# A change to a kernel

A Trainium2 kernel in Tile for eight cores. Each change is traced through the code before it is run; then its result is given, and at the end why.

## The inputs

From the reference program:

~~~python
D_MODEL = 1024
BATCH = 1
SEQ = 512
DEPTH = 1
EPS = 1e-6
POOL_WINDOWS = (2, 4, 8, 16)
POOL_GROUP = D_MODEL // 8
POOL_WIDTH = len(POOL_WINDOWS) * POOL_GROUP
DIL_PAIRS = ((128, 1), (512, 4), (2048, 16))
DIL_HEADS_PER_GROUP = 4
DIL_HEADS = len(DIL_PAIRS) * DIL_HEADS_PER_GROUP
DIL_HEAD_DIM = 64
DIL_QKV_WIDTH = DIL_HEADS * DIL_HEAD_DIM
DIL_OUT_WIDTH = DIL_HEADS_PER_GROUP * DIL_HEAD_DIM
REL_BUCKETS = 32
REL_MAX_DIST = 2048
SB_HEADS = 4
SB_HEAD_DIM = 128
SB_WIDTH = SB_HEADS * SB_HEAD_DIM
SB_BLOCK = 128
S5_WIDTH = D_MODEL // 2
S5_CH = 16
S5_GROUPS = S5_WIDTH // S5_CH
S5_STATE = 64
FFN_HIDDEN = ((8 * D_MODEL + 3 * 256 - 1) // (3 * 256)) * 256
N_BRANCHES = 4
IN_WIDTH = POOL_WIDTH + 3 * DIL_QKV_WIDTH + 3 * SB_WIDTH + S5_WIDTH
BRANCH_WIDTHS = (POOL_WIDTH, DIL_OUT_WIDTH, SB_WIDTH, S5_WIDTH)
BRANCH_WIDTH = sum(BRANCH_WIDTHS)
kernel_name = 'hybrid_gated_mixer_trunk'
~~~

The reference program's inputs, by name, type and shape, before any split over the cores:

~~~text
x: bfloat16 [1, 512, 1024]
attn_norm_g: bfloat16 [1, 1024]
w_in: bfloat16 [1, 1024, 4864]
pool_w: bfloat16 [1, 4, 128, 128]
pool_scale: bfloat16 [1, 512]
rel_bias: bfloat16 [32, 12]
s5_a_re: bfloat16 [1, 32, 64]
s5_a_im: bfloat16 [1, 32, 64]
s5_log_dt: bfloat16 [1, 32]
s5_b_re: bfloat16 [1, 32, 64, 16]
s5_b_im: bfloat16 [1, 32, 64, 16]
s5_c_re: bfloat16 [1, 32, 16, 64]
s5_c_im: bfloat16 [1, 32, 16, 64]
s5_d: bfloat16 [1, 512]
s5_w_glu: bfloat16 [1, 512, 1024]
w_branch: bfloat16 [1, 1792, 1024]
w_gate: bfloat16 [1, 4, 1024, 1024]
w_out: bfloat16 [1, 1024, 1024]
ffn_norm_g: bfloat16 [1, 1024]
w_up: bfloat16 [1, 1024, 5632]
w_down: bfloat16 [1, 2816, 1024]
final_norm_g: bfloat16 [1024]
~~~

## The kernel

This version passes the check below. Parts that the changes do not touch are left out, as marked.

~~~python
import math
import numpy as np
import ml_dtypes
from concourse import mybir, bass
from concourse.ap import AP
BF = mybir.dt.bfloat16
F32 = mybir.dt.float32
A = mybir.AluOpType
ACT = mybir.ActivationFunctionType
AX = mybir.AxisListType
RSQ = mybir.ActivationFunctionType.Abs_reciprocal_sqrt
RG = [list(range(8))]
PAIR = ("core_a", "core_b")
ALL8 = ("core_a", "core_b", "hbm")
POOL_W = (2, 4, 8, 16)
NEG = -1.0e30
def input_shard_spec():
    return {
        "pool_w": (None, PAIR, None, None),
        "pool_scale": (None, PAIR),
        "s5_a_re": (None, ALL8, None),
        "s5_a_im": (None, ALL8, None),
# ... lines 23 to 33 left out
def _bucket(dist):
    exact = 16
    df = np.maximum(dist, 1).astype(np.float32)
    large = exact + (np.log(df / np.float32(exact)) / np.float32(math.log(2048 / exact)) * np.float32(16)).astype(np.int32)
    large = np.minimum(large, 31)
    return np.where(dist < exact, dist, large)
# ... lines 40 to 62 left out
    ident = np.eye(128, dtype=np.float32)
# ... lines 64 to 84 left out
    sel = np.zeros((128, 5, 64), np.float32)
# ... lines 86 to 88 left out
        for fq in range(4):
            sel[p, fq, (p % 16) * 4 + fq] = 1.0
    return cid, band.reshape(8 * 128, 1024).astype(bf), mask.reshape(2 * 128, 1024).astype(bf), sel.reshape(128, 320).astype(bf)
def kernel(tc, ins, outs):
    nc = tc.nc
    V, G, S, T, D = nc.vector, nc.gpsimd, nc.scalar, nc.tensor, nc.sync
# ... lines 95 to 100 left out
    with tc.sbuf_pool(name="sb", bufs=1) as sb, tc.psum_pool(name="psum", bufs=8) as pp, \
            tc.tile_pool(name="dram", bufs=1, space=bass.MemoryType.DRAM) as dp:
# ... lines 103 to 106 left out
        def ps(dt=F32):
            return pp.tile([128, 512 if dt == F32 else 1024], dt, name="ps")
        def st(shape, dt, name, tag=None, bufs=None):
            kw = {}
            if tag:
                kw["tag"] = tag
            if bufs:
                kw["bufs"] = bufs
            return sb.tile(shape, dt, name=name, **kw)
        def sm(shape, dt=F32, tag=None, bufs=None):
            _n[0] += 1
            return st(shape, dt, f"sm{_n[0]}", tag, bufs)
        def scr():
            _n[0] += 1
            return sb.tile([128, 520], F32, name=f"scr{_n[0]}", tag="scr", bufs=4)
# ... lines 122 to 126 left out
        ev_m = st([128, 2, 8, 256], BF, "ev_m")
        ev_x1 = st([128, 2, 8, 256], BF, "ev_x1")
        ev_ss = st([8, 2, 256], F32, "ev_ss")
        ev_p = st([128, 2, 2, 1024], BF, "ev_p")
# ... lines 131 to 136 left out
        D.dma_start(out=x[0][:], in_=xin[:, 0, :])
        D.dma_start(out=x[1][:], in_=xin[:, 1, :])
        D.dma_start(out=cid[:, 0:128], in_=c_id[:, 0:128])
        D.dma_start(out=x[2][:], in_=xin[:, 2, :])
        D.dma_start(out=g_attn[:], in_=ins["attn_norm_g"][0].rearrange("(p k) -> p k", k=8))
        D.dma_start(out=x[3][:], in_=xin[:, 3, :])
        ident, anti, iota, pairb = [cid[:, i * 128:(i + 1) * 128] for i in range(4)]
# ... lines 144 to 147 left out
        G.dma_start(out=prm[:, 2:4], in_=ins["s5_a_im"][0].rearrange("(j g) p -> (g p) j", g=2))
        G.dma_start(out=prm[:, 0:2], in_=ins["s5_a_re"][0].rearrange("(j g) p -> (g p) j", g=2))
        win = ins["w_in"][0].rearrange("(p k) c -> p k c", k=8)
        wA = st([128, 8, 2, 64], BF, "wA")
        D.dma_start(out=wA[:, :, 1, :], in_=win[:, :, bass.ds(4352 + pid * 64, 64)])
        D.dma_start(out=wA[:, :, 0, :], in_=win[:, :, bass.ds(1280 + pr * 64, 64)])
        bri = st([128, 2, 2, 16], BF, "bri")
        D.dma_start(out=bri[:, 0], in_=ins["s5_b_re"][0].rearrange("(j g) p c -> (g p) j c", g=2))
        D.dma_start(out=bri[:, 1], in_=ins["s5_b_im"][0].rearrange("(j g) p c -> (g p) j c", g=2))
        D.dma_start(out=cid[:, 128:512], in_=c_id[:, 128:512])
# ... lines 158 to 161 left out
        D.dma_start(out=relc[0:32, :], in_=ins["rel_bias"].rearrange("b (g h) -> b g h", h=4)[:, :, bass.ds(pr, 1)])
        oh = st([33, 9 * 256], BF, "oh", "ohp0")
        D.dma_start(out=oh[:], in_=c_oh[:, :])
        D.dma_start(out=wC[:, :, 2, :], in_=win[:, :, bass.ds(512 + 2 * 256 + pr * 64, 64)])
# ... lines 166 to 169 left out
        D.dma_start(out=wD[:], in_=win[:, :, bass.ds(2816 + pr * 128, 128)])
        wB = st([128, 8, 128], BF, "wB", "wbo")
        D.dma_start(out=wB[:], in_=win[:, :, bass.ds(3328 + pr * 128, 128)])
        wV = st([128, 8, 448], BF, "wV", "wvd")
        D.dma_start(out=wV[:, :, 0:64], in_=win[:, :, bass.ds(2048 + pr * 64, 64)])
        fd = dp.tile([18, 128], BF, name="fd")
# ... lines 176 to 178 left out
        bbz = sm([128, 4, 2, 2, 64], BF)
        cc16 = sm([128, 5, 2, 2, 32], BF)
        c1z = st([128, 256], BF, "c1z")
        lp = sm([128, 5, 2, 2])
        hre, him = sm([128, 2, 130], BF), sm([128, 2, 130], BF)
        kT = st([128, 4, 64], BF, "kT")
        onescol = st([128, 1], BF, "onescol")
        ones8 = st([8, 128], F32, "ones8")
        ones128 = st([128, 128], BF, "ones128")
        epsc, nhalf, neg1, ebase = [cst[:, i:i + 1] for i in range(4)]
# ... lines 189 to 195 left out
        dt_, pf = sm([128, 2]), sm([128, 6])
        def xh(k, lo=0, n=256):
            return xT[:, k, bass.ds(hf * 256 + lo, n)]
        def proj(wsl, rhs, n, m0=0, m1=128):
            p = ps()
            for k in range(8):
                T.matmul(p[m0:m1, 0:n], lhsT=wsl(k), rhs=rhs(k), start=(k == 0), stop=(k == 7))
            return p
        xa = lambda k: xT[:, k, :]
        def rst(lo, hi):
            S.activation(rsx[:, lo:hi], ssx[:, lo:hi], RSQ, bias=epsc)
        def dgm(r):
            V.tensor_scalar(out=dg[:, r], in0=ident, scalar1=rsx[:, r:r + 1], scalar2=None, op0=A.mult)
        def xtr(r):
            pt = [ps(), ps()]
            xv = x[r][:].rearrange("p (q k) -> p k q", k=8)
            for k in range(8):
                T.matmul(pt[k // 4][:, (k % 4) * 128:(k % 4 + 1) * 128], lhsT=xv[:, k, :], rhs=dg[:, r], start=True, stop=True, skip_group_check=True)
            return pt
        def xev_v(r, pt, hh):
            V.tensor_tensor(out=xT[:, 4 * hh:4 * hh + 4, r * 128:(r + 1) * 128], in0=pt[hh][:].rearrange("p (k q) -> p k q", k=4),
                            in1=g_attn[:, 4 * hh:4 * hh + 4].unsqueeze(2).to_broadcast([128, 4, 128]), op=A.mult)
        gaf = st([128, 8], F32, "gaf")
        def xev_a(r, pt, hh):
            for k in range(4):
                S.activation(xT[:, 4 * hh + k, r * 128:(r + 1) * 128], pt[hh][:, k * 128:(k + 1) * 128], ACT.Copy, scale=gaf[:, 4 * hh + k:4 * hh + k + 1])
        with tc.manual_schedule(engines={mybir.EngineType.DVE, mybir.EngineType.PE, mybir.EngineType.Activation, mybir.EngineType.Pool}):
            S.preload_act_table_set("abs_reciprocal_sqrt_and_small")
            for i, v in enumerate((1e-6, -0.5, -1.0, math.e)):
                V.memset(cst[:, i:i + 1], v)
            V.memset(relc[32:33, :], NEG)
            V.memset(onescol[:], 1.0)
            V.memset(ones8[:], 1.0 / 1024)
            V.memset(ones128[:], 1.0)
            V.memset(bbz[:], 0.0)
            V.memset(cc16[:], 0.0)
            V.memset(c1z[0:64], 0.0)
            V.memset(lp[:, 0, 0], 1.0)
            V.memset(lp[:, 0, 1], 0.0)
            V.memset(hre[:, :, 0:2], 0.0)
            V.memset(him[:, :, 0:2], 0.0)
            V.memset(kT[64:128], 0.0)
            pw = ps()
            for _ in range(3):
                T.matmul(pw[:], lhsT=x[0][:, 0:128], rhs=x[0][:, 0:512], start=True, stop=True)
            S.activation(junk[:], x[0][:], ACT.Square, scale=1.0 / 32, accum_out=ssx[:, 0:1])
            V.tensor_tensor_reduce(out=junk2[:], in0=x[1][:], in1=x[1][:], scale=1.0 / 1024, scalar=0.0, op0=A.mult, op1=A.add, accum_out=ssx[:, 1:2])
            rst(0, 1)
            dgm(0)
            pt0 = xtr(0)
            V.tensor_copy(out=gaf[:], in_=g_attn[:])
            S.activation(junk[:], x[2][:], ACT.Square, scale=1.0 / 32, accum_out=ssx[:, 2:3])
            rst(1, 3)
            xev_v(0, pt0, 0)
            dgm(1)
            dgm(2)
            pt1 = xtr(1)
            S.activation(junk[:], x[3][:], ACT.Square, scale=1.0 / 32, accum_out=ssx[:, 3:4])
            rst(3, 4)
            xev_v(0, pt0, 1)
            pt2 = xtr(2)
            G.tensor_copy(out=pf[:], in_=prm[:])
            ar, ai, ld = pf[:, 0:2], pf[:, 2:4], pf[:, 4:6]
            G.tensor_tensor(out=dt_[:], in0=ebase.to_broadcast([128, 2]), in1=ld, op=A.pow)
            m2, t2, xr, th = sm([128, 2]), sm([128, 2]), sm([128, 2]), sm([128, 2])
            G.tensor_tensor(out=xr[:], in0=ar, in1=dt_[:], op=A.mult)
# ... lines 262 to 269 left out
            MAGIC = 12582912.0
# ... lines 271 to 280 left out
            PI_ = 3.1415925
# ... lines 282 to 332 left out
            V.tensor_tensor(out=qq[1][:], in0=t5[:], in1=m2[:], op=A.mult)
            def cpow(k0, k1, b):
                n = k1 - k0
                u1, u2 = sm([128, n, 2, 2]), sm([128, n, 2, 2])
                bc = lambda q: lp[:, b, q].unsqueeze(1).unsqueeze(1).to_broadcast([128, n, 2, 2])
                V.tensor_tensor(out=u1[:], in0=lp[:, k0 - b:k1 - b], in1=bc(0), op=A.mult)
                V.tensor_tensor(out=u2[:], in0=lp[:, k0 - b:k1 - b], in1=bc(1), op=A.mult)
                V.tensor_tensor(out=lp[:, k0:k1, 0], in0=u1[:, :, 0], in1=u2[:, :, 1], op=A.subtract)
                V.tensor_tensor(out=lp[:, k0:k1, 1], in0=u1[:, :, 1], in1=u2[:, :, 0], op=A.add)
            cpow(2, 3, 1)
            cpow(3, 5, 2)
            bbc = sm([128, 2, 2, 16])
            u1, u2 = sm([128, 2, 2, 16]), sm([128, 2, 2, 16])
            for q in range(2):
                V.tensor_tensor(out=u1[:, q], in0=bri[:, q], in1=qq[0][:].unsqueeze(2).to_broadcast([128, 2, 16]), op=A.mult)
                V.tensor_tensor(out=u2[:, q], in0=bri[:, q], in1=qq[1][:].unsqueeze(2).to_broadcast([128, 2, 16]), op=A.mult)
            V.tensor_tensor(out=bbc[:, 0], in0=u1[:, 0], in1=u2[:, 1], op=A.subtract)
            V.tensor_tensor(out=bbc[:, 1], in0=u1[:, 1], in1=u2[:, 0], op=A.add)
            def power(E, src, nk, q, c, f=None):
                o = sm([128, nk, 2, 16], F32, "pw4", 8)
                E.tensor_tensor(out=o[:], in0=src[:, q].unsqueeze(1).to_broadcast([128, nk, 2, 16]),
                                in1=(lp[:, 0:nk, c] if f is None else f).unsqueeze(3).to_broadcast([128, nk, 2, 16]), op=A.mult)
                return o
            rr, ii = power(V, bbc, 4, 0, 0), power(V, bbc, 4, 1, 1)
            ri, ir = power(G, bbc, 4, 0, 1), power(G, bbc, 4, 1, 0)
            for g in range(2):
                gs = slice(g * 64, (g + 1) * 64)
                for j in range(2):
                    cs_ = slice(32 * j + 16 * g, 32 * j + 16 * g + 16)
                    V.tensor_tensor(out=bbz[gs, :, 0, j, cs_], in0=rr[gs, :, j], in1=ii[gs, :, j], op=A.subtract)
                    (G if g == 0 else V).tensor_tensor(out=bbz[gs, :, 1, j, cs_], in0=ri[gs, :, j], in1=ir[gs, :, j], op=A.add)
            ang = sm([128, 2, 2, 128], F32, "an", 2)
            for j in range(2):
                V.tensor_scalar(out=ang[:, 1, j], in0=iota, scalar1=f4[:, j:j + 1], scalar2=None, op0=A.mult)
                V.tensor_scalar(out=ang[:, 0, j], in0=iota, scalar1=f4[:, j:j + 1], scalar2=0.25, op0=A.mult, op1=A.add)
            rnd = sm([128, 2, 2, 128], F32, "an", 2)
            V.tensor_scalar(out=rnd[:], in0=ang[:], scalar1=MAGIC, scalar2=MAGIC, op0=A.add, op1=A.subtract)
            rot = sm([128, 2, 2, 128], BF)
            S.activation(t0[:], p0[:], ACT.Copy)
            pft = ps()
            for blk in range(9):
# ... lines 374 to 418 left out
            V.tensor_tensor(out=ang[:], in0=ang[:], in1=rnd[:], op=A.subtract)
            p = proj(lambda k: wC[:, k, 4, :], xh, 256, 0, 64)
            c3 = st([64, 256], BF, "c3")
            S.activation(c3[:], p[0:64, 0:256], ACT.Copy)
            pc = ps(BF)
            for q in range(2):
                for g in range(2):
                    T.transpose(pc[g * 64:(g + 1) * 64, q * 64:(q + 1) * 64], cri[:, q, :], ident[0:64, 0:64])
            S.activation(rot[:], ang[:], ACT.Sin, scale=6.283185)
            rc, rs_ = rot[:, 0], rot[:, 1]
            ccp = sm([128, 2, 2, 16])
            for g in range(2):
                S.activation(ccp[g * 64:(g + 1) * 64],
                             pc[g * 64:(g + 1) * 64, 0:128].rearrange("p (q j g c) -> p q j g c", q=2, j=2, g=2)[:, :, :, g, :], ACT.Copy)
            p = proj(lambda k: wD[:, k, :], xh, 256)
            qTs = st([128, 256], BF, "qTs")
            S.activation(qTs[:], p[:, 0:256], ACT.Copy)
            nli = sm([128, 5, 2])
            G.tensor_scalar(out=nli[:], in0=lp[:, :, 1], scalar1=-1.0, scalar2=None, op0=A.mult)
            rr, ri = power(G, ccp, 5, 0, 0), power(G, ccp, 5, 0, 1, nli[:])
            ir, ii = power(G, ccp, 5, 1, 0), power(G, ccp, 5, 1, 1)
            for g in range(2):
                gs = slice(g * 64, (g + 1) * 64)
                G.tensor_tensor(out=cc16[gs, :, 0, :, 16 * g:16 * g + 16], in0=rr[gs], in1=ii[gs], op=A.subtract)
                G.tensor_tensor(out=cc16[gs, :, 1, :, 16 * g:16 * g + 16], in0=ri[gs], in1=ir[gs], op=A.subtract)
            plf, gff, pairm = sm([128, 1]), sm([128, 1]), sm([128, 128])
            G.tensor_copy(out=plf[:], in_=plsc[:])
            G.tensor_copy(out=gff[:], in_=gffn[:])
            G.tensor_copy(out=pairm[:], in_=pairb)
            dfl = sm([128, 1])
            G.tensor_copy(out=dfl[64:128], in_=dsk[64:128])
            diagd = sm([128, 64], BF)
            G.tensor_scalar(out=diagd[64:128], in0=ident[64:128, 64:128], scalar1=dfl[64:128], scalar2=None, op0=A.mult)
            V.tensor_tensor(out=mag4[:], in0=mag[:], in1=mag[:], op=A.mult)
            V.tensor_tensor(out=mag4[:], in0=mag4[:], in1=mag4[:], op=A.mult)
            uT = t0
            pv = ps()
            for q in range(2):
                for j in range(2):
                    for r in range(4):
                        T.matmul(pv[:, (q * 2 + j) * 128:(q * 2 + j + 1) * 128], lhsT=bT[64:128, 3 - r, q, j, :],
                                 rhs=uT[64:128, r * 128:(r + 1) * 128], start=(r == 0), stop=(r == 3), skip_group_check=True)
            pvs = sm([128, 512], BF)
            S.activation(pvs[:], pv[:], ACT.Copy)
            pxo = ps(BF)
            for r in range(4):
                T.transpose(pxo[:, r * 128:(r + 1) * 128], x[r][:, bass.ds(pid * 128, 128)], ident)
            xos = st([128, 512], BF, "xos")
            V.tensor_copy(out=xos[:], in_=pxo[:, 0:512])
            wg = [st([128, 8, 128], BF, f"wg{b}", f"xg{b}") for b in range(4)]
            for b in range(2):
# ... lines 470 to 476 left out
            wb_dil = st([64, 4, 128], BF, "wb_dil")
            p = proj(lambda k: wB[:, k, :], xa, 512)
            kTs = st([128, 512], BF, "kTs", "e1")
            S.activation(kTs[:].rearrange("p (a r) -> p r a", r=4), p[:].rearrange("p (r a) -> p r a", r=4), ACT.Copy)
            pss = []
            def dscore(i):
                pa, pb = ps(), ps()
                qs = slice(i * 128, (i + 1) * 128)
                T.matmul(pa[:], lhsT=anti, rhs=hk[i][:, 0:4, :].rearrange("p a b -> p (a b)"), start=True, stop=False)
                T.matmul(pa[:], lhsT=c1[0:64, qs], rhs=t0[0:64, :], start=False, stop=True)
                T.matmul(pb[:, 0:256], lhsT=anti, rhs=hk[i][:, 4:6, :].rearrange("p a b -> p (a b)"), start=True, stop=False, skip_group_check=True)
                T.matmul(pb[:, 0:128], lhsT=c1z[:, qs], rhs=c2[:, qs], start=False, stop=False, skip_group_check=True)
                T.matmul(pb[:, 128:256], lhsT=c2[0:64, qs], rhs=c3[0:64, qs], start=False, stop=True, skip_group_check=True)
                pss.append((pa, pb))
            S.preload_act_table_set("exp_and_others")
            ss_ = []
            def sbs(i):
                pz = ps()
                T.matmul(pz[:], lhsT=qTs[:, i * 128:(i + 1) * 128], rhs=kTs[:], start=True, stop=True)
                s_ = scr()[:, 0:512]
                S.activation(s_, pz[:], ACT.Tanh, scale=0.5 / math.sqrt(128.0))
                ss_.append(s_)
            dscore(0)
            sbs(0)
            pk = ps()
            for k in range(4):
                for j in range(2):
                    for q in range(2):
                        T.matmul(pk[64 + 32 * j:96 + 32 * j, k * 32:(k + 1) * 32], lhsT=bbz[:, k, q, j, 32 * j:32 * j + 32], rhs=cc16[:, 0, q, j, :],
                                 start=(q == 0), stop=(q == 1), skip_group_check=True)
            for j in range(2):
                S.activation(kT[64 + 32 * j:96 + 32 * j, :, 32 * j:32 * j + 32],
                             pk[64 + 32 * j:96 + 32 * j, 0:128].rearrange("p (k c) -> p k c", k=4), ACT.Copy)
            sbs(1)
            G.tensor_tensor(out=kT[64:128, 0, :], in0=kT[64:128, 0, :], in1=diagd[64:128, :], op=A.add)
            py = ps()
            first = {0: True, 64: True}
            for k in range(4):
                for o, r0 in ((0, 0), (64, 2)):
                    lo, hi = max(k, r0), r0 + 2
                    if lo < hi:
                        T.matmul(py[o:o + 64, (lo - r0) * 128:256], lhsT=kT[64:128, k, :], rhs=uT[64:128, (lo - k) * 128:(hi - k) * 128],
                                 start=first[o], stop=False, skip_group_check=True)
                        first[o] = False
            pvv = pvs[:].rearrange("p (q j a) -> p q j a", q=2, j=2)
            m1, m2_, m3, m4 = [sm([128, 2, 128], BF, "k1", 10) for _ in range(4)]
# ... lines 523 to 527 left out
            V.tensor_tensor(out=m1[:], in0=m1[:], in1=m2_[:], op=A.add)
            V.tensor_tensor(out=m3[:], in0=m3[:], in1=m4[:], op=A.subtract)
            for j in range(2):
                for src, dst in ((m1, gre), (m3, gim)):
                    V.tensor_tensor_scan(out=dst[:, j], data0=mag4[:, j:j + 1].to_broadcast([128, 128]), data1=src[:, j],
                                         initial=0.0, op0=A.mult, op1=A.add)
            n1, n2, n3, n4 = [sm([128, 2, 128], BF, "k1", 10) for _ in range(4)]
            V.tensor_tensor(out=n1[:], in0=gre[:], in1=rc, op=A.mult)
            V.tensor_tensor(out=n2[:], in0=gim[:], in1=rs_, op=A.mult)
            V.tensor_tensor(out=n3[:], in0=gim[:], in1=rc, op=A.mult)
            V.tensor_tensor(out=hre[:, :, 2:130], in0=n1[:], in1=n2[:], op=A.subtract)
            V.tensor_tensor(out=n4[:], in0=gre[:], in1=rs_, op=A.mult)
            V.tensor_tensor(out=him[:, :, 2:130], in0=n3[:], in1=n4[:], op=A.add)
            vrow = []
            def value_rows(s):
                p = ps()
                for k in range(8):
                    T.matmul(p[:, 0:320], lhsT=xT[:, k, s * 128:(s + 1) * 128], rhs=wV[:, k, 0:320], start=(k == 0), stop=(k == 7))
                v = st([128, 320], BF, f"vrow{s}")
                S.activation(v[:], p[:, 0:320], ACT.Copy)
                vrow.append(v)
            for r in range(4):
                o = 64 * (r // 2)
                for j in range(2):
                    for q, hh in ((0, hre), (1, him)):
                        T.matmul(py[o + 32 * j:o + 32 * j + 32, (r % 2) * 128:(r % 2 + 1) * 128], lhsT=cc16[:, r + 1, q, j, :], rhs=hh[:, j, 1:129],
                                 start=False, stop=(q == 1), skip_group_check=True)
            dscore(1)
            mxs = []
            def smax(i):
                pa, pb = pss[i]
                mx = sm([128, 2])
                V.tensor_reduce(out=mx[:, 0:1], in_=pa[:], axis=AX.X, op=A.max)
                V.tensor_reduce(out=mx[:, 1:2], in_=pb[:, 0:256], axis=AX.X, op=A.max)
                nm = sm([128, 1])
                V.tensor_scalar(out=nm[:], in0=mx[:, 0:1], scalar1=mx[:, 1:2], scalar2=-1.0, op0=A.max, op1=A.mult)
                mxs.append(nm)
            pes = []
            def sexp(i):
                pa, pb = pss[i]
                nm = mxs[i]
                pe = st([128, 768], BF, f"pe{i}", f"pw{i}")
                den = sm([128, 2])
                S.activation(pe[:, 0:512], pa[:], ACT.Exp, bias=nm[:], accum_out=den[:, 0:1])
                S.activation(pe[:, 512:768], pb[:, 0:256], ACT.Exp, bias=nm[:], accum_out=den[:, 1:2])
                rd = sm([128, 1])
                V.tensor_tensor(out=rd[:], in0=den[:, 0:1], in1=den[:, 1:2], op=A.add)
                V.reciprocal(rd[:], rd[:])
                V.tensor_scalar(out=pe[:], in0=pe[:], scalar1=rd[:], scalar2=None, op0=A.mult)
                pes.append(pe)
# ... lines 578 to 594 left out
            def sbw(i):
                P = scr()
                V.tensor_scalar(out=ss_[i], in0=ss_[i], scalar1=-0.5, scalar2=0.5, op0=A.mult, op1=A.add)
                V.memset(P[:, 512:513], 1.0)
                V.tensor_tensor_scan(out=P[:, 0:512][:, ::-1], data0=ss_[i][:, ::-1], data1=mask[:, i, ::-1], initial=1.0, op0=A.mult, op1=A.max)
                w_ = st([128, 512], BF, f"w_{i}", f"sw{i}")
                V.tensor_tensor(out=w_[:], in0=P[:, 1:513], in1=P[:, 0:512], op=A.subtract)
                ws.append(w_)
            sbw(0)
            sexp(1)
        D.dma_start(out=wb_pool[:], in_=wbr[0:512, :].rearrange("(k p) c -> p k c", p=128))
        D.dma_start(out=wb_dil[:], in_=wbr[512:768, :].rearrange("(k p) c -> p k c", p=64))
# ... lines 607 to 609 left out
        D.dma_start(out=wb_ss[:], in_=wbr[768:1792, :].rearrange("(k p) c -> p k c", p=128))
        wo = st([128, 8, 128], BF, "wo", "wbo")
        D.dma_start(out=wo[:], in_=ins["w_out"][0].rearrange("(k p) c -> p k c", p=128))
        wup = [st([128, 8, 352], BF, f"wup{q}", f"wup{q}") for q in range(2)]
        up_in = ins["w_up"][0].rearrange("(k p) c -> p k c", p=128)
        for q in range(2):
            D.dma_start(out=wup[q][:], in_=up_in[:, :, bass.ds(q * 2816 + pid * 352, 352)])
        sel = st([128, 5, 64], BF, "sel")
        D.dma_start(out=sel[:], in_=c_sel[:, :].rearrange("p (q r) -> p q r", q=5))
        g4 = st([4, 256], BF, "g4")
        D.dma_start(out=g4[:], in_=ins["final_norm_g"].rearrange("(q c) -> q c", q=4))
        gfin = st([64, 256], BF, "gfin")
        with tc.collective(replica_groups=RG, shared_outs=[e[:] for e in evs], sems=20) as cx:
            sems = list(cx.sems)
            def gather(ev, mine, pat="R p f -> S p R f", dst=None, **kw):
                r = sems.pop(0)
                d = ev[:] if dst is None else dst
                kw = kw or {"repeat": pat}
                inc = cx.remote_dma_broadcast_einops(d, mine, remote_sem=r, **kw)
                cx.wait_inc(r, inc, acquire=[d])
            for h in range(2):
                gather(ev_gel, gl[64 * h:64 * h + 64, :], dst=ev_gel[:, :, h * 256:(h + 1) * 256], repeat="R (p c) f -> S (R p) c f", sizes={"c": 4})
            value_rows(1)
            value_rows(2)
# ... lines 634 to 643 left out
            def gates(h, bs=range(4)):
                hs = slice(64 * h, 64 * h + 64)
                for b in bs:
                    p = ps()
                    for k in range(8):
                        T.matmul(p[:, 0:256], lhsT=wg[b][:, k, :], rhs=xT[:, k, :].rearrange("p (r a) -> p r a", r=4)[:, :, hs], start=(k == 0), stop=(k == 7))
                    gth[h, b] = st([128, 256], BF, f"gth{b}_{h}")
                    S.activation(gth[h, b][:], p[:, 0:256], ACT.Tanh, scale=0.5)
# ... lines 652 to 685 left out
            for s in range(4):
                T.matmul(po[0:64, 0:256], lhsT=vrow[s][:, 0:64], rhs=pTt[:, s].rearrange("p i q -> p (i q)"), start=(s == 0), stop=False, skip_group_check=True)
            for i in range(2):
                for g in range(2):
                    T.matmul(po[0:64, i * 128:(i + 1) * 128], lhsT=v12[i][:, g * 64:(g + 1) * 64], rhs=pTt[:, 4 + g, i, :],
                             start=False, stop=(g == 1), skip_group_check=True)
            ydil = st([64, 256], BF, "ydil")
            S.activation(ydil[:], po[0:64, 0:256], ACT.Copy)
            gather(ev_dil, ydil[:])
            po2 = ps()
            for r in range(4):
                T.matmul(po2[:, 0:256], lhsT=vrow[r][:, 64:192], rhs=wTs[:, r].rearrange("p i q -> p (i q)"), start=(r == 0), stop=(r == 3))
            ysb = st([128, 256], BF, "ysb")
            S.activation(ysb[:], po2[:, 0:256], ACT.Copy)
            gather(ev_sb, ysb[:])
            gates(0, (2, 3))
            tc.keep_in_program_order(S.preload_act_table_set("silu_and_others"))
            pgf = ps()
            T.matmul(pgf[0:64, 0:256], lhsT=sel[0:4, 4, :], rhs=g4[:], start=True, stop=True)
            S.activation(gfin[:], pgf[0:64, 0:256], ACT.Copy)
            def branch(mms, n=256):
                p = ps()
                for i, (l, r_) in enumerate(mms):
                    T.matmul(p[:, 0:n], lhsT=l, rhs=r_, start=(i == 0), stop=(i == len(mms) - 1))
                return p
            quad = lambda t: t.rearrange("p (r a) -> p r a", r=4)
            mrgs = []
            def merge(h):
                hs = slice(64 * h, 64 * h + 64)
                def pair_r(ev, hd):
                    return ev[:, 2 * hd:2 * hd + 2, :].rearrange("p b (c a) -> p (b c) a", c=2)[:, :, hs]
                gv = [gth[h, b][:].rearrange("p (r a) -> p r a", r=4) for b in range(4)]
                a0, a1, a2 = [quad(sm([128, 256], F32, "acc", 4)[:]) for _ in range(3)]
                a3 = quad(sm([128, 256], F32, "acc", 4)[:])
                p = branch([(wb_pool[:, hd, :], pair_r(ev_pool, hd)) for hd in range(4)])
                V.scalar_tensor_tensor(out=a1, in0=gv[0], scalar=1.0, in1=quad(p[:, 0:256]), op0=A.add, op1=A.mult)
                p = branch([(wb_dil[:, hd, :], pair_r(ev_dil, hd)) for hd in range(4)])
                V.scalar_tensor_tensor(out=a0, in0=gv[1], scalar=1.0, in1=quad(p[:, 0:256]), op0=A.add, op1=A.mult)
                V.tensor_tensor(out=a0, in0=a0, in1=a1, op=A.add)
                p = branch([(wb_ss[:, 4 + hd, :], pair_r(ev_glu, hd)) for hd in range(4)])
                V.scalar_tensor_tensor(out=a3, in0=gv[3], scalar=1.0, in1=quad(p[:, 0:256]), op0=A.add, op1=A.mult)
                V.scalar_tensor_tensor(out=a3, in0=a3, scalar=0.25, in1=a0, op0=A.mult, op1=A.add)
                p = branch([(wb_ss[:, hd, :], pair_r(ev_sb, hd)) for hd in range(4)])
                V.scalar_tensor_tensor(out=a2, in0=gv[2], scalar=1.0, in1=quad(p[:, 0:256]), op0=A.add, op1=A.mult)
                mrg = st([128, 256], BF, f"mrg{h}")
                mrgs.append(mrg)
                for u in range(2):
                    V.tensor_tensor(out=mrg[:, u * 128:(u + 1) * 128].rearrange("p (s i r) -> p r s i", s=8, r=4),
                                    in0=a2.rearrange("p r (s u i) -> p r s u i", s=8, u=2)[:, :, :, u],
                                    in1=a3.rearrange("p r (s u i) -> p r s u i", s=8, u=2)[:, :, :, u], op=A.add)
                gather(ev_m, mrg[:], dst=ev_m[:, h])
            x1bs, x1ts = [], []
            def wout(h):
                hs = slice(256 * h, 256 * h + 256)
                p = branch([(wo[:, r, :], ev_m[:, h, r, :]) for r in range(8)])
                x1b = st([128, 256], BF, f"x1b{h}")
                V.scalar_tensor_tensor(out=x1b[:], in0=p[:, 0:256], scalar=0.5, in1=xoT[:, hs], op0=A.mult, op1=A.add)
                x1g = st([128, 256], BF, f"x1g{h}")
                V.tensor_scalar(out=x1g[:], in0=x1b[:], scalar1=gff[:], scalar2=None, op0=A.mult)
                gather(ev_x1, x1g[:], dst=ev_x1[:, h])
                x1bs.append(x1b)
            def sumsq(h):
                x1b = x1bs[h]
                sq = st([128, 256], BF, f"sq{h}")
                S.activation(sq[:], x1b[:], ACT.Square)
                p = ps()
                T.matmul(p[0:1, 0:256], lhsT=onescol[:], rhs=sq[:], start=True, stop=True)
                ssr = sm([1, 256])
                S.activation(ssr[:], p[0:1, 0:256], ACT.Copy)
                gather(ev_ss, ssr[:], "R p f -> S (R p) f", dst=ev_ss[:, h])
                pt = ps(BF)
                for u in range(2):
                    T.transpose(pt[:, u * 128:(u + 1) * 128], x1b[:, u * 128:(u + 1) * 128], ident)
                x1t = st([128, 256], BF, f"x1t{h}")
                S.activation(x1t[:], pt[:, 0:256], ACT.Copy)
                x1ts.append(x1t)
            hT = [[st([128, 256], BF, f"hT{m}_{h}") for m in range(3)] for h in range(2)]
            MS = ((0, 128), (128, 128), (256, 96))
            rbc, rcol = [None, None], [None, None]
            def rstd(h):
                p = ps()
                for u in range(2):
                    T.matmul(p[:, u:u + 1], lhsT=ev_ss[:, h, u * 128:(u + 1) * 128], rhs=ones8[:, 0:1], start=True, stop=True, skip_group_check=True)
                rc_ = sm([128, 2])
                V.tensor_scalar(out=rc_[:], in0=p[:, 0:2], scalar1=1e-6, scalar2=None, op0=A.add)
                G.tensor_tensor(out=rc_[:], in0=rc_[:], in1=nhalf.to_broadcast([128, 2]), op=A.pow)
                dr = st([128, 2, 128], BF, f"dr{h}")
                for u in range(2):
                    V.tensor_scalar(out=dr[:, u], in0=ident, scalar1=rc_[:, u:u + 1], scalar2=None, op0=A.mult)
                drs[h] = dr, rc_
            drs = {}
            def rstd_b(h):
                dr, rc_ = drs[h]
                p2 = ps()
                T.matmul(p2[:, 0:256], lhsT=ones128[:], rhs=dr[:].rearrange("p u t -> p (u t)"), start=True, stop=True)
                rb = sm([128, 256])
                S.activation(rb[:], p2[:, 0:256], ACT.Copy)
                rbc[h], rcol[h] = rb, rc_
            ups = {}
            def up(h, m):
                m0, mn = MS[m]
                pg, pu = ps(), ps()
                for o, q in ((pg, 0), (pu, 1)):
                    for r in range(8):
                        T.matmul(o[0:mn, 0:256], lhsT=wup[q][:, r, m0:m0 + mn], rhs=ev_x1[:, h, r, :], start=(r == 0), stop=(r == 7))
                ups[h, m] = pg, pu
            def act(h, m):
                mn = MS[m][1]
                pg, pu = ups[h, m]
                g1_ = sm([128, 256], F32, "g1_", 2)
                th_ = sm([128, 256], F32, "th_", 2)
                V.tensor_tensor(out=g1_[0:mn], in0=pg[0:mn, 0:256], in1=rbc[h][0:mn], op=A.mult)
                S.activation(th_[0:mn], g1_[0:mn], ACT.Silu)
                V.tensor_tensor(out=hT[h][m][0:mn], in0=th_[0:mn], in1=pu[0:mn, 0:256], op=A.mult)
            def down(h):
                part = st([128, 2, 1024], BF, f"part{h}", ["ohp0", "part1"][h])
                for u in range(2):
                    pd = [ps(), ps()]
                    for ms in ((0, 1), (2,)):
                        for hh in range(2):
                            for m in ms:
                                mn = MS[m][1]
                                T.matmul(pd[hh][:], lhsT=hT[h][m][0:mn, u * 128:(u + 1) * 128], rhs=wdn[0:mn, m, hh * 512:(hh + 1) * 512],
                                         start=(m == 0), stop=(m == 2))
                    S.mul(part[:, u, 0:512], pd[0][:], rcol[h][:, u:u + 1])
                    V.tensor_scalar(out=part[:, u, 512:1024], in0=pd[1][:], scalar1=rcol[h][:, u:u + 1], scalar2=None, op0=A.mult)
                    own = part[:, u, bass.ds(pid * 128, 128)]
                    V.tensor_tensor(out=own, in0=own, in1=x1ts[h][:, u * 128:(u + 1) * 128], op=A.add)
                    gather(ev_p, part[:, u], dst=ev_p[:, h, u], rearrange="R (S p) f -> S (R p) f")
            fps, sfs = {}, {}
            def final_a(h, u):
                p = ps()
                for fq in range(4):
                    T.matmul(p[0:64, 0:256], lhsT=sel[:, fq, :], rhs=ev_p[:, h, u, fq * 256:(fq + 1) * 256],
                             start=(fq == 0), stop=(fq == 3))
                sf = sm([64, 1])
                S.activation(sm([128, 256], F32, "th_", 2)[0:64], p[0:64, 0:256], ACT.Square, scale=1.0 / 32, accum_out=sf[:])
                fps[h, u], sfs[h, u] = p, sf
            def final_b(h, u):
                p = fps[h, u]
                p2 = ps()
                T.matmul(p2[0:64, 0:1], lhsT=pairm[0:64, 0:64], rhs=sfs[h, u][:], start=True, stop=True)
                rf = sm([64, 1])
                if h == 0:
                    V.tensor_scalar(out=rf[:], in0=p2[0:64, 0:1], scalar1=1e-6, scalar2=None, op0=A.add)
                    G.tensor_tensor(out=rf[:], in0=rf[:], in1=nhalf[0:64], op=A.pow)
                else:
                    S.activation(rf[:], p2[0:64, 0:1], RSQ, bias=epsc[0:64])
                fin = st([64, 256], BF, f"fin{h}{u}")
                V.scalar_tensor_tensor(out=fin[:], in0=p[0:64, 0:256], scalar=rf[:], in1=gfin[:], op0=A.mult, op1=A.mult)
                gather(ev_m, fin[:], dst=ev_m[u * 64:(u + 1) * 64, h])
                D.dma_start(out=outs[0][0][h * 256:(h + 1) * 256, :].rearrange("(c t) d -> c t d", t=32)[:, u * 16:(u + 1) * 16, :].rearrange("c t (q d) -> (t q) c d", q=4),
                            in_=ev_m[u * 64:(u + 1) * 64, h])
            merge(0)
            wdn = st([128, 3, 1024], BF, "wdn", "wvd")
            V.tensor_copy(out=wdn[0:1, 0:3, 0:1], in_=mrgs[0][0:1, 0:3].unsqueeze(2))
            D.dma_start(out=wdn[:, 0:2, :], in_=ins["w_down"][0, 0:256, :].rearrange("(k p) c -> p k c", p=128))
            D.dma_start(out=wdn[0:96, 2, :], in_=ins["w_down"][0, 256:352, :])
            gates(1)
            wout(0)
            merge(1)
            sumsq(0)
            up(0, 0)
            rstd(0)
            up(0, 1)
            rstd_b(0)
            wout(1)
            up(0, 2)
            sumsq(1)
            act(0, 0)
            act(0, 1)
            act(0, 2)
            rstd(1)
            up(1, 0)
            rstd_b(1)
            act(1, 0)
            down(0)
            up(1, 1)
            act(1, 1)
            final_a(0, 0)
            up(1, 2)
            act(1, 2)
            final_a(0, 1)
            final_b(0, 0)
            tc.keep_in_program_order(S.preload_act_table_set("abs_reciprocal_sqrt_and_small"))
            down(1)
            final_b(0, 1)
            final_a(1, 0)
            final_a(1, 1)
            final_b(1, 0)
            final_b(1, 1)
~~~

## The check

Each version is built for the chip and then run in the instruction-level simulator with its race detector on. The run must end, and the outputs must be finite and agree with the reference within bounds. A version can fail by a data race, a semaphore race, a deadlock, NaN or inf, wrong values, a read of memory that it has not written, or a refusal by the build. The simulator fills memory that was never written with NaN and refuses most reads of bytes that still belong to an earlier tile. Tile gives a tile its slot at its first write; tiles of one tag take their slots in the order in which the code first writes them, while other ready work may be reordered; a deadlock over slots is found when the kernel is built. The race detector takes semaphore waits and drains, with what follows from them, as order. Queue order serves between TensorE's matmuls and transposes, except in the row-tile case below; on another engine it does not order a compute instruction's write after an earlier compute instruction's read, whatever the distance. It also counts as data races, when nothing orders them, two engines on one PSUM bank and 32-partition quadrant, reads included; two matmuls from different row tiles of one tiling mode into one bank and quadrant; and two Pool instructions in which different Q7 cores both read or both write the same 16 partitions, the cores being counted from each operand's start partition. A wait on an engine's compute instruction covers its earlier compute instructions. Most reads of SBUF or PSUM bytes last written under another tensor's name are refused, padding included.

## Change 1, to the kernel above

~~~diff
--- before.py
+++ after.py
@@ -216,17 +216,24 @@
             V.tensor_tensor(out=xT[:, 4 * hh:4 * hh + 4, r * 128:(r + 1) * 128], in0=pt[hh][:].rearrange("p (k q) -> p k q", k=4),
                             in1=g_attn[:, 4 * hh:4 * hh + 4].unsqueeze(2).to_broadcast([128, 4, 128]), op=A.mult)
         gaf = st([128, 8], F32, "gaf")
+        def warm(n):
+            pw = ps()
+            for _ in range(n):
+                T.matmul(pw[:], lhsT=ones128[:], rhs=wz[:], start=True, stop=True)
+        wz = st([128, 512], BF, "wz", "e1")
         def xev_a(r, pt, hh):
             for k in range(4):
                 S.activation(xT[:, 4 * hh + k, r * 128:(r + 1) * 128], pt[hh][:, k * 128:(k + 1) * 128], ACT.Copy, scale=gaf[:, 4 * hh + k:4 * hh + k + 1])
         with tc.manual_schedule(engines={mybir.EngineType.DVE, mybir.EngineType.PE, mybir.EngineType.Activation, mybir.EngineType.Pool}):
             S.preload_act_table_set("abs_reciprocal_sqrt_and_small")
+            V.memset(ones128[:], 1.0)
+            V.memset(wz[:], 0.0)
+            warm(7)
             for i, v in enumerate((1e-6, -0.5, -1.0, math.e)):
                 V.memset(cst[:, i:i + 1], v)
             V.memset(relc[32:33, :], NEG)
             V.memset(onescol[:], 1.0)
             V.memset(ones8[:], 1.0 / 1024)
-            V.memset(ones128[:], 1.0)
             V.memset(bbz[:], 0.0)
             V.memset(cc16[:], 0.0)
             V.memset(c1z[0:64], 0.0)
@@ -235,14 +242,12 @@
             V.memset(hre[:, :, 0:2], 0.0)
             V.memset(him[:, :, 0:2], 0.0)
             V.memset(kT[64:128], 0.0)
-            pw = ps()
-            for _ in range(3):
-                T.matmul(pw[:], lhsT=x[0][:, 0:128], rhs=x[0][:, 0:512], start=True, stop=True)
             S.activation(junk[:], x[0][:], ACT.Square, scale=1.0 / 32, accum_out=ssx[:, 0:1])
             V.tensor_tensor_reduce(out=junk2[:], in0=x[1][:], in1=x[1][:], scale=1.0 / 1024, scalar=0.0, op0=A.mult, op1=A.add, accum_out=ssx[:, 1:2])
             rst(0, 1)
             dgm(0)
             pt0 = xtr(0)
+            warm(2)
             V.tensor_copy(out=gaf[:], in_=g_attn[:])
             S.activation(junk[:], x[2][:], ACT.Square, scale=1.0 / 32, accum_out=ssx[:, 2:3])
             rst(1, 3)
@@ -348,10 +353,10 @@
                 V.tensor_tensor(out=u2[:, q], in0=bri[:, q], in1=qq[1][:].unsqueeze(2).to_broadcast([128, 2, 16]), op=A.mult)
             V.tensor_tensor(out=bbc[:, 0], in0=u1[:, 0], in1=u2[:, 1], op=A.subtract)
             V.tensor_tensor(out=bbc[:, 1], in0=u1[:, 1], in1=u2[:, 0], op=A.add)
-            def power(E, src, nk, q, c, f=None):
+            def power(E, src, nk, q, c, f=None, k0=0):
                 o = sm([128, nk, 2, 16], F32, "pw4", 8)
                 E.tensor_tensor(out=o[:], in0=src[:, q].unsqueeze(1).to_broadcast([128, nk, 2, 16]),
-                                in1=(lp[:, 0:nk, c] if f is None else f).unsqueeze(3).to_broadcast([128, nk, 2, 16]), op=A.mult)
+                                in1=(lp[:, k0:k0 + nk, c] if f is None else f).unsqueeze(3).to_broadcast([128, nk, 2, 16]), op=A.mult)
                 return o
             rr, ii = power(V, bbc, 4, 0, 0), power(V, bbc, 4, 1, 1)
             ri, ir = power(G, bbc, 4, 0, 1), power(G, bbc, 4, 1, 0)
@@ -435,20 +440,20 @@
             S.activation(qTs[:], p[:, 0:256], ACT.Copy)
             nli = sm([128, 5, 2])
             G.tensor_scalar(out=nli[:], in0=lp[:, :, 1], scalar1=-1.0, scalar2=None, op0=A.mult)
-            rr, ri = power(G, ccp, 5, 0, 0), power(G, ccp, 5, 0, 1, nli[:])
-            ir, ii = power(G, ccp, 5, 1, 0), power(G, ccp, 5, 1, 1)
+            dfl = sm([128, 1])
+            G.tensor_copy(out=dfl[64:128], in_=dsk[64:128])
+            diagd = sm([128, 64], BF)
+            G.tensor_scalar(out=diagd[64:128], in0=ident[64:128, 64:128], scalar1=dfl[64:128], scalar2=None, op0=A.mult)
+            rr, ri = power(G, ccp, 4, 0, 0, k0=1), power(G, ccp, 4, 0, 1, nli[:, 1:5])
+            ir, ii = power(G, ccp, 4, 1, 0, k0=1), power(G, ccp, 4, 1, 1, k0=1)
             for g in range(2):
                 gs = slice(g * 64, (g + 1) * 64)
-                G.tensor_tensor(out=cc16[gs, :, 0, :, 16 * g:16 * g + 16], in0=rr[gs], in1=ii[gs], op=A.subtract)
-                G.tensor_tensor(out=cc16[gs, :, 1, :, 16 * g:16 * g + 16], in0=ri[gs], in1=ir[gs], op=A.subtract)
+                G.tensor_tensor(out=cc16[gs, 1:5, 0, :, 16 * g:16 * g + 16], in0=rr[gs], in1=ii[gs], op=A.subtract)
+                G.tensor_tensor(out=cc16[gs, 1:5, 1, :, 16 * g:16 * g + 16], in0=ri[gs], in1=ir[gs], op=A.subtract)
             plf, gff, pairm = sm([128, 1]), sm([128, 1]), sm([128, 128])
             G.tensor_copy(out=plf[:], in_=plsc[:])
             G.tensor_copy(out=gff[:], in_=gffn[:])
             G.tensor_copy(out=pairm[:], in_=pairb)
-            dfl = sm([128, 1])
-            G.tensor_copy(out=dfl[64:128], in_=dsk[64:128])
-            diagd = sm([128, 64], BF)
-            G.tensor_scalar(out=diagd[64:128], in0=ident[64:128, 64:128], scalar1=dfl[64:128], scalar2=None, op0=A.mult)
             V.tensor_tensor(out=mag4[:], in0=mag[:], in1=mag[:], op=A.mult)
             V.tensor_tensor(out=mag4[:], in0=mag4[:], in1=mag4[:], op=A.mult)
             uT = t0
@@ -460,6 +465,10 @@
                                  rhs=uT[64:128, r * 128:(r + 1) * 128], start=(r == 0), stop=(r == 3), skip_group_check=True)
             pvs = sm([128, 512], BF)
             S.activation(pvs[:], pv[:], ACT.Copy)
+            for g in range(2):
+                gs = slice(g * 64, (g + 1) * 64)
+                for q in range(2):
+                    S.activation(cc16[gs, 0, q, :, 16 * g:16 * g + 16], ccp[gs, q], ACT.Copy, scale=1.0 - 2.0 * q)
             pxo = ps(BF)
             for r in range(4):
                 T.transpose(pxo[:, r * 128:(r + 1) * 128], x[r][:, bass.ds(pid * 128, 128)], ident)
@@ -488,6 +497,18 @@
                 T.matmul(pb[:, 0:128], lhsT=c1z[:, qs], rhs=c2[:, qs], start=False, stop=False, skip_group_check=True)
                 T.matmul(pb[:, 128:256], lhsT=c2[0:64, qs], rhs=c3[0:64, qs], start=False, stop=True, skip_group_check=True)
                 pss.append((pa, pb))
+            pk = ps()
+            for k in range(4):
+                for j in range(2):
+                    for q in range(2):
+                        T.matmul(pk[64 + 32 * j:96 + 32 * j, k * 32:(k + 1) * 32], lhsT=bbz[:, k, q, j, 32 * j:32 * j + 32], rhs=cc16[:, 0, q, j, :],
+                                 start=(q == 0), stop=False, skip_group_check=True)
+            for j in range(2):
+                js = slice(64 + 32 * j, 96 + 32 * j)
+                T.matmul(pk[js, 0:32], lhsT=ident[js, js], rhs=diagd[js, 32 * j:32 * j + 32], start=False, stop=True, skip_group_check=True)
+            for j in range(2):
+                S.activation(kT[64 + 32 * j:96 + 32 * j, :, 32 * j:32 * j + 32],
+                             pk[64 + 32 * j:96 + 32 * j, 0:128].rearrange("p (k c) -> p k c", k=4), ACT.Copy)
             S.preload_act_table_set("exp_and_others")
             ss_ = []
             def sbs(i):
@@ -498,17 +519,7 @@
                 ss_.append(s_)
             dscore(0)
             sbs(0)
-            pk = ps()
-            for k in range(4):
-                for j in range(2):
-                    for q in range(2):
-                        T.matmul(pk[64 + 32 * j:96 + 32 * j, k * 32:(k + 1) * 32], lhsT=bbz[:, k, q, j, 32 * j:32 * j + 32], rhs=cc16[:, 0, q, j, :],
-                                 start=(q == 0), stop=(q == 1), skip_group_check=True)
-            for j in range(2):
-                S.activation(kT[64 + 32 * j:96 + 32 * j, :, 32 * j:32 * j + 32],
-                             pk[64 + 32 * j:96 + 32 * j, 0:128].rearrange("p (k c) -> p k c", k=4), ACT.Copy)
             sbs(1)
-            G.tensor_tensor(out=kT[64:128, 0, :], in0=kT[64:128, 0, :], in1=diagd[64:128, :], op=A.add)
             py = ps()
             first = {0: True, 64: True}
             for k in range(4):
@@ -546,6 +557,7 @@
                 v = st([128, 320], BF, f"vrow{s}")
                 S.activation(v[:], p[:, 0:320], ACT.Copy)
                 vrow.append(v)
+            warm(2)
             for r in range(4):
                 o = 64 * (r // 2)
                 for j in range(2):
@@ -618,7 +630,7 @@
         D.dma_start(out=sel[:], in_=c_sel[:, :].rearrange("p (q r) -> p q r", q=5))
         g4 = st([4, 256], BF, "g4")
         D.dma_start(out=g4[:], in_=ins["final_norm_g"].rearrange("(q c) -> q c", q=4))
-        gfin = st([64, 256], BF, "gfin")
+        gfin = st([128, 256], BF, "gfin")
         with tc.collective(replica_groups=RG, shared_outs=[e[:] for e in evs], sems=20) as cx:
             sems = list(cx.sems)
             def gather(ev, mine, pat="R p f -> S p R f", dst=None, **kw):
@@ -701,8 +713,9 @@
             gates(0, (2, 3))
             tc.keep_in_program_order(S.preload_act_table_set("silu_and_others"))
             pgf = ps()
-            T.matmul(pgf[0:64, 0:256], lhsT=sel[0:4, 4, :], rhs=g4[:], start=True, stop=True)
-            S.activation(gfin[:], pgf[0:64, 0:256], ACT.Copy)
+            for u in range(2):
+                T.matmul(pgf[64 * u:64 * u + 64, 0:256], lhsT=sel[0:4, 4, :], rhs=g4[:], start=True, stop=True, skip_group_check=True)
+            S.activation(gfin[:], pgf[:, 0:256], ACT.Copy)
             def branch(mms, n=256):
                 p = ps()
                 for i, (l, r_) in enumerate(mms):
@@ -710,7 +723,7 @@
                 return p
             quad = lambda t: t.rearrange("p (r a) -> p r a", r=4)
             mrgs = []
-            def merge(h):
+            def merge(h, mid=None):
                 hs = slice(64 * h, 64 * h + 64)
                 def pair_r(ev, hd):
                     return ev[:, 2 * hd:2 * hd + 2, :].rearrange("p b (c a) -> p (b c) a", c=2)[:, :, hs]
@@ -722,6 +735,8 @@
                 p = branch([(wb_dil[:, hd, :], pair_r(ev_dil, hd)) for hd in range(4)])
                 V.scalar_tensor_tensor(out=a0, in0=gv[1], scalar=1.0, in1=quad(p[:, 0:256]), op0=A.add, op1=A.mult)
                 V.tensor_tensor(out=a0, in0=a0, in1=a1, op=A.add)
+                if mid:
+                    mid()
                 p = branch([(wb_ss[:, 4 + hd, :], pair_r(ev_glu, hd)) for hd in range(4)])
                 V.scalar_tensor_tensor(out=a3, in0=gv[3], scalar=1.0, in1=quad(p[:, 0:256]), op0=A.add, op1=A.mult)
                 V.scalar_tensor_tensor(out=a3, in0=a3, scalar=0.25, in1=a0, op0=A.mult, op1=A.add)
@@ -772,14 +787,13 @@
                 dr = st([128, 2, 128], BF, f"dr{h}")
                 for u in range(2):
                     V.tensor_scalar(out=dr[:, u], in0=ident, scalar1=rc_[:, u:u + 1], scalar2=None, op0=A.mult)
-                drs[h] = dr, rc_
+                drs[h] = dr, rc_, p
             drs = {}
             def rstd_b(h):
-                dr, rc_ = drs[h]
-                p2 = ps()
-                T.matmul(p2[:, 0:256], lhsT=ones128[:], rhs=dr[:].rearrange("p u t -> p (u t)"), start=True, stop=True)
+                dr, rc_, p2 = drs[h]
+                T.matmul(p2[:, 256:512], lhsT=ones128[:], rhs=dr[:].rearrange("p u t -> p (u t)"), start=True, stop=True, skip_group_check=True)
                 rb = sm([128, 256])
-                S.activation(rb[:], p2[:, 0:256], ACT.Copy)
+                S.activation(rb[:], p2[:, 256:512], ACT.Copy)
                 rbc[h], rcol[h] = rb, rc_
             ups = {}
             def up(h, m):
@@ -813,29 +827,34 @@
                     V.tensor_tensor(out=own, in0=own, in1=x1ts[h][:, u * 128:(u + 1) * 128], op=A.add)
                     gather(ev_p, part[:, u], dst=ev_p[:, h, u], rearrange="R (S p) f -> S (R p) f")
             fps, sfs = {}, {}
-            def final_a(h, u):
+            def out_rows(h, u):
+                return outs[0][0][h * 256:(h + 1) * 256, :].rearrange("(c t) d -> c t d", t=32)[:, u * 16:(u + 1) * 16, :].rearrange("c t (q d) -> (t q) c d", q=4)
+            def final_a(h, us):
+                lo, hi = 64 * us[0], 64 * us[-1] + 64
                 p = ps()
-                for fq in range(4):
-                    T.matmul(p[0:64, 0:256], lhsT=sel[:, fq, :], rhs=ev_p[:, h, u, fq * 256:(fq + 1) * 256],
-                             start=(fq == 0), stop=(fq == 3))
-                sf = sm([64, 1])
-                S.activation(sm([128, 256], F32, "th_", 2)[0:64], p[0:64, 0:256], ACT.Square, scale=1.0 / 32, accum_out=sf[:])
-                fps[h, u], sfs[h, u] = p, sf
-            def final_b(h, u):
-                p = fps[h, u]
+                for u in us:
+                    for fq in range(4):
+                        T.matmul(p[64 * u:64 * u + 64, 0:256], lhsT=sel[:, fq, :], rhs=ev_p[:, h, u, fq * 256:(fq + 1) * 256],
+                                 start=(fq == 0), stop=(fq == 3), skip_group_check=True)
+                sf = sm([128, 1])
+                S.activation(sm([128, 256], F32, "th_", 2)[lo:hi], p[lo:hi, 0:256], ACT.Square, scale=1.0 / 32, accum_out=sf[lo:hi])
+                fps[h, us], sfs[h, us] = p, sf
+            def final_b(h, us):
+                lo, hi = 64 * us[0], 64 * us[-1] + 64
+                p = fps[h, us]
                 p2 = ps()
-                T.matmul(p2[0:64, 0:1], lhsT=pairm[0:64, 0:64], rhs=sfs[h, u][:], start=True, stop=True)
-                rf = sm([64, 1])
+                T.matmul(p2[lo:hi, 0:1], lhsT=pairm[lo:hi, lo:hi], rhs=sfs[h, us][lo:hi], start=True, stop=True)
+                rf = sm([128, 1])
                 if h == 0:
-                    V.tensor_scalar(out=rf[:], in0=p2[0:64, 0:1], scalar1=1e-6, scalar2=None, op0=A.add)
-                    G.tensor_tensor(out=rf[:], in0=rf[:], in1=nhalf[0:64], op=A.pow)
+                    V.tensor_scalar(out=rf[lo:hi], in0=p2[lo:hi, 0:1], scalar1=1e-6, scalar2=None, op0=A.add)
+                    G.tensor_tensor(out=rf[lo:hi], in0=rf[lo:hi], in1=nhalf[lo:hi], op=A.pow)
                 else:
-                    S.activation(rf[:], p2[0:64, 0:1], RSQ, bias=epsc[0:64])
-                fin = st([64, 256], BF, f"fin{h}{u}")
-                V.scalar_tensor_tensor(out=fin[:], in0=p[0:64, 0:256], scalar=rf[:], in1=gfin[:], op0=A.mult, op1=A.mult)
-                gather(ev_m, fin[:], dst=ev_m[u * 64:(u + 1) * 64, h])
-                D.dma_start(out=outs[0][0][h * 256:(h + 1) * 256, :].rearrange("(c t) d -> c t d", t=32)[:, u * 16:(u + 1) * 16, :].rearrange("c t (q d) -> (t q) c d", q=4),
-                            in_=ev_m[u * 64:(u + 1) * 64, h])
+                    S.activation(rf[lo:hi], p2[lo:hi, 0:1], RSQ, bias=epsc[lo:hi])
+                fin = st([128, 256], BF, f"fin{h}{us[0]}")
+                V.scalar_tensor_tensor(out=fin[lo:hi], in0=p[lo:hi, 0:256], scalar=rf[lo:hi], in1=gfin[lo:hi], op0=A.mult, op1=A.mult)
+                gather(ev_m, fin[lo:hi], dst=ev_m[lo:hi, h])
+                for u in us:
+                    D.dma_start(out=out_rows(h, u), in_=ev_m[u * 64:(u + 1) * 64, h])
             merge(0)
             wdn = st([128, 3, 1024], BF, "wdn", "wvd")
             V.tensor_copy(out=wdn[0:1, 0:3, 0:1], in_=mrgs[0][0:1, 0:3].unsqueeze(2))
@@ -843,13 +862,12 @@
             D.dma_start(out=wdn[0:96, 2, :], in_=ins["w_down"][0, 256:352, :])
             gates(1)
             wout(0)
-            merge(1)
-            sumsq(0)
+            merge(1, lambda: sumsq(0))
             up(0, 0)
             rstd(0)
             up(0, 1)
+            wout(1)
             rstd_b(0)
-            wout(1)
             up(0, 2)
             sumsq(1)
             act(0, 0)
@@ -862,15 +880,13 @@
             down(0)
             up(1, 1)
             act(1, 1)
-            final_a(0, 0)
             up(1, 2)
             act(1, 2)
-            final_a(0, 1)
-            final_b(0, 0)
+            final_a(0, (0, 1))
+            final_b(0, (0, 1))
             tc.keep_in_program_order(S.preload_act_table_set("abs_reciprocal_sqrt_and_small"))
             down(1)
-            final_b(0, 1)
-            final_a(1, 0)
-            final_a(1, 1)
-            final_b(1, 0)
-            final_b(1, 1)
+            final_a(1, (0,))
+            final_a(1, (1,))
+            final_b(1, (0,))
+            final_b(1, (1,))
~~~

### Trace

1. Hunks in order.
- New `warm(n)`: one `ps()` bank, n matmuls of `ones128` by `wz`. New `wz`, [128, 512] BF, pool `sb`, tag `"e1"`.
- `ones128` memset moved up, `wz` memset added, `warm(7)` replaces three matmuls on `x[0]`. `warm(2)` added after `xtr(0)`.
- `power` gains `k0`. The second set runs on four powers instead of five. `dfl` and `diagd` move up; `cc16[:, 1:5]` is written by Pool.
- `cc16[gs, 0, q]` is now written by four Activation copies after `pvs`.
- The `pk` block moves above `dscore(0)`, every stop becomes False, and two matmuls with `ident`/`diagd` are added to columns 0:32. The Pool add into `kT` goes.
- Third `warm(2)` after the `value_rows` definition, before the `py` loop over r.
- `gfin` and `pgf` grow to 128 partitions. `merge` takes `mid`. `rstd_b` reuses the bank of `rstd`, columns 256:512.
- `final_a`/`final_b` take a tuple of halves; the call order at the end changes.

2. Early warm-up. `V.memset(ones128[:], 1.0)` and `V.memset(wz[:], 0.0)` precede `warm(7)`, so both operands are written under their own names. Output is [128, 512] fp32, one full 2 KiB bank, each matmul with start=True. No other engine reads `pw`, and two TensorE writes into it from the same full row tile are in queue order. Nothing fails here.

3. Does tag `"e1"` hold for all of `wz`'s reads? The pool is `sbuf_pool(name="sb", bufs=1)`, and `st` passes no bufs for `wz`, nor for `kTs = st([128, 512], BF, "kTs", "e1")`. On these lines the tag has one slot. `wz` takes it at its first write, the memset at the start. `kTs` is first written by `S.activation(kTs[:]...)` before `dscore` is defined.
The accesses of `wz` are: memset, `warm(7)`, `warm(2)` after `xtr(0)`, and the third `warm(2)`, which stands after `sbs(1)`. Its release depends on all of them, the last included.
TensorE is among the engines of `manual_schedule`, so its order is the written one:
- `kTs` projection;
- `pk` matmuls;
- `dscore(0)`;
- `sbs(0)`, which has `T.matmul(pz[:], lhsT=qTs[...], rhs=kTs[:])`;
- `sbs(1)`, the same;
- the first `py` matmuls;
- `warm(2)` reading `wz`.
So the write of `kTs` waits for the release of `wz`; that release waits for the third `warm(2)`; that stands on TensorE behind `sbs(0)`; and `sbs(0)` waits for the write of `kTs`. The cycle is closed.

4. Could something open the cycle? The third `warm(2)` is at the indentation of the `manual_schedule` body, not inside `value_rows`, so it runs once, there. A second slot would open it, but no printed line gives `"e1"` a bufs count. An unseen user of that tag in the left-out lines before `kTs` would only wait on `wz` earlier. The cycle stands: a deadlock over slots, found when the kernel is built.

5. Powers. `lp[:, k0:k0 + nk, c]` with k0=1, nk=4 is `lp[:, 1:5]`, and `nli[:, 1:5]` matches; shapes are [128, 4, 2, 16]. Writes go to `cc16[gs, 1:5]`. At index 0, `lp` is (1, 0): the old q=0 was the real part of `ccp`, and the old q=1 was minus the imaginary part. `scale=1.0 - 2.0 * q` gives +1 and -1. Same values; the zero columns come from `V.memset(cc16[:], 0.0)`. This closes.

6. Does the added `ident`/`diagd` matmul add to the bank as intended? Take j=0, partitions 64:96. First trip k=0: q=0 start=True clears the bits of the bank in that quadrant and writes columns 0:32; q=1 adds. At k=1, q=0 start=True on columns 32:64. The Trainium skill, on the PSUM page, states that a `first_mm` matmul clears the written bits of the whole 2 KiB bank in the quadrants it writes. So the bits of columns 0:32 are now clear. k=2 and k=3 clear again, and k=3 leaves only columns 96:128 set.
Then `T.matmul(pk[js, 0:32], lhsT=ident[js, js], rhs=diagd[js, ...], start=False, ...)` finds clear bits and overwrites. `kT[64:128, 0, :]` becomes the diagonal alone, and the k=0 product is lost. The quadrant of j=1 behaves the same. Nothing is NaN, and the lag-0 kernel of the S5 branch is wrong. This is a second fault, of values, which a run would meet only if the build went through.

7. Row tiles in `pk`: `ident[js, js]` has K=32 on rows 64 or 96, while the `bbz` matmuls use 128 rows. The two K=32 matmuls write different quadrants (64:96 and 96:128), so no two row tiles of one mode share a bank and quadrant. `diagd[64:128]` is written by Pool before use. No race follows from this.

8. `rstd_b`: `p2[:, 256:512]` with start=True in the bank that holds columns 0:2 clears bits, not data, and the earlier columns are completed matmuls. Its input `dr` derives from `rc_`, which V read out of `p[:, 0:2]`, so the matmul follows that read. This closes.

9. Tail. In `final_a(0, (0, 1))`, u=0 writes partitions 0:64 and u=1 writes 64:128, each with its own start in its own quadrants. `sf` is [128, 1]. For u=1 alone `lo, hi = 64, 128`, and `pairm[64:128, 64:128]`, `sfs[...][64:128]`, `p2[64:128]` line up. `gfin` now has 128 written rows, since two matmuls fill `pgf[:, 0:256]`. `gather` is called once fewer, within `sems=20`. `merge(1, lambda: sumsq(0))` needs `x1bs[0]`, appended by `wout(0)` just before. These close.

10. Weighing. Two faults were found. The slot cycle over `"e1"` holds on every schedule that keeps TensorE in written order and is met by the build. The cleared written bits in `pk` would give wrong values but need a run. The forecast is a deadlock through `wz` and `kTs`, met first.

Verdict before the run: it deadlocks (chance of passing: 2 in 100).

### Result

The version deadlocked.

~~~text
concourse.bass_interp.DeadlockException: Deadlock detected!
Tile kTs_608 (needed by I-609, InstActivation from kernel.py::489) is waiting for a slot of tag 'e1' of pool 'sb' (bufs=1); all of that tag's slots are held by wz_183.
If the tiles on a line above must be live at the same time, raise bufs= for their tag or give some of them another tag.
Core 0, ins I-629, InstActivation from kernel.py::510 deadlocked waiting for instruction I-609, InstActivation from kernel.py::489 to start in instruction I-629
Core 0, ins I-630, InstActivation from kernel.py::510 deadlocked waiting for instruction I-629, InstActivation from kernel.py::510 to start in instruction I-630
Core 0, ins I-631, InstLoadActFuncSet from kernel.py::512 deadlocked waiting for instruction I-630, InstActivation from kernel.py::510 to start in instruction I-631
Core 0, ins I-640, InstMatmult from kernel.py::516 deadlocked waiting for instruction I-609, InstActivation from kernel.py::489 to complete in instruction I-640
Core 0, ins I-642, InstActivation from kernel.py::518 deadlocked waiting for instruction I-640, InstMatmult from kernel.py::516 to complete in instruction I-642
Core 0, ins I-642, InstActivation from kernel.py::518 deadlocked waiting for instruction I-631, InstLoadActFuncSet from kernel.py::512 to start in instruction I-642
Core 0, ins I-644, InstMatmult from kernel.py::516 deadlocked waiting for instruction I-609, InstActivation from kernel.py::489 to complete in instruction I-644
Core 0, ins I-644, InstMatmult from kernel.py::516 deadlocked waiting for instruction I-640, InstMatmult from kernel.py::516 to start in instruction I-644
Core 0, ins I-646, InstActivation from kernel.py::518 deadlocked waiting for instruction I-644, InstMatmult from kernel.py::516 to complete in instruction I-646
Core 0, ins I-646, InstActivation from kernel.py::518 deadlocked waiting for instruction I-640, Ins
~~~

## Trying a fix

Step 3 found this: kTs_608, written by I-609 (line 489), waits for the e1 slot of wz_183; I-640 and I-644 (line 516) wait for I-609. The last warm call needs another operand. Step 6's fault in pk is mended too. The message is cut at its end.

~~~diff
--- before.py
+++ after.py
@@ -217,8 +217,8 @@
                             in1=g_attn[:, 4 * hh:4 * hh + 4].unsqueeze(2).to_broadcast([128, 4, 128]), op=A.mult)
         gaf = st([128, 8], F32, "gaf")
-        def warm(n):
+        def warm(n, rhs=None):
             pw = ps()
             for _ in range(n):
-                T.matmul(pw[:], lhsT=ones128[:], rhs=wz[:], start=True, stop=True)
+                T.matmul(pw[:], lhsT=ones128[:], rhs=wz[:] if rhs is None else rhs, start=True, stop=True)
         wz = st([128, 512], BF, "wz", "e1")
         def xev_a(r, pt, hh):
@@ -503,8 +503,8 @@
                     for q in range(2):
                         T.matmul(pk[64 + 32 * j:96 + 32 * j, k * 32:(k + 1) * 32], lhsT=bbz[:, k, q, j, 32 * j:32 * j + 32], rhs=cc16[:, 0, q, j, :],
-                                 start=(q == 0), stop=False, skip_group_check=True)
-            for j in range(2):
-                js = slice(64 + 32 * j, 96 + 32 * j)
-                T.matmul(pk[js, 0:32], lhsT=ident[js, js], rhs=diagd[js, 32 * j:32 * j + 32], start=False, stop=True, skip_group_check=True)
+                                 start=(q == 0), stop=(q == 1 and k > 0), skip_group_check=True)
+                    if k == 0:
+                        js = slice(64 + 32 * j, 96 + 32 * j)
+                        T.matmul(pk[js, 0:32], lhsT=ident[64:128, js], rhs=diagd[64:128, 32 * j:32 * j + 32], start=False, stop=True, skip_group_check=True)
             for j in range(2):
                 S.activation(kT[64 + 32 * j:96 + 32 * j, :, 32 * j:32 * j + 32],
@@ -558,5 +558,5 @@
                 S.activation(v[:], p[:, 0:320], ACT.Copy)
                 vrow.append(v)
-            warm(2)
+            warm(2, pvs[:])
             for r in range(4):
                 o = 64 * (r // 2)
~~~

The last read of wz is now the second warm call, ahead of the kTs projection, so the e1 slot comes free. pvs is fully written, has no shared tag and adds no space. In pk the diagonal is added while the bits of columns 0:32 are set; later starts leave its data alone. Both diagonal matmuls use rows 64:128, so one row tile. The PSUM slots and the rewritten tail remain the main risk. Chance of passing: 82 in 100.

The patched version passed the check.

The run confirms the three hunks together: the slot cycle is gone and the values agree; the patched version was not run on a chip. The patch cures the fault. The need for the `pk` hunk is not proven by the check. All three warm-ups stay; the last one now depends on `pvs` instead of `wz`. A tag of its own for `wz` would also open the cycle, at 1 KiB per partition; that was not run, and whether the room is there is not printed.

## Why change 1 failed

The rule, from the code and the message: with one slot per tag, no use of the earlier tile may wait, by queue order or through data, for the later tile's first write or for anything that needs it. Here the wait is by queue order. Before the change the warm-up matmuls read `x[0]`, so nothing on the printed lines held the `"e1"` slot when `kTs` was first written.

For `pk`, the PSUM page of the Trainium skill gives the rule: a start clears the written bits of its whole bank in the quadrants that it writes, and a later matmul without start overwrites there. Before the change each pair of products was finished before the next start, and the diagonal was added by Pool in `kT`. No run shows a failure from this point; it rests on the page.

On a chip. The build stops while the instructions are being ordered, so no program exists and nothing reaches a chip.

The trace in hindsight. The forecast was right, and steps 3 and 4 decided it. Steps 1, 3 and 4 say "third `warm(2)`"; the calls are `warm(7)`, `warm(2)`, `warm(2)`, so it is the third `warm` and the second `warm(2)`. Step 4's doubt about a second slot is settled by `bufs=1` in the message.
Step 6's rule holds by the PSUM page, but its "which a run would meet" is unproven. The first run stopped before any values, and the patched version had both points mended, so neither shows whether the check would have caught it.

To carry over. When a scratch tile borrows the one-slot tag of a later tile, check that no use of it, including one added far below, waits by its queue or through its data for anything that needs the later tile.
